# A change to a kernel

A Trainium2 kernel in raw Bass. Each change is traced through the code before it is run; then its result is given, and at the end why.

## The inputs

From the reference program:

~~~python
D_MODEL = 1024
BATCH = 1
SEQ = 2048
DEPTH = 1
DEC_BATCH = 8
DEC_SEQ = 4
PAST_LEN = 4096
PAGE_SIZE = 128
R_HEADS = 8
R_HEAD_DIM = 64
R_WIDTH = R_HEADS * R_HEAD_DIM
DECAY_RANK = 64
ICLR_RANK = 64
SHIFT_WIDTH = 3 * R_WIDTH + DECAY_RANK + ICLR_RANK
GN_EPS = 64e-5
A_HEADS = 8
A_KV_HEADS = 2
A_HEAD_DIM = 64
A_WIDTH = A_HEADS * A_HEAD_DIM
A_GROUP = A_HEADS // A_KV_HEADS
KV_WIDTH = A_KV_HEADS * A_HEAD_DIM
IDX_HEADS = 8
IDX_DIM = 32
TOPK_MAX = 256
Q_BLOCK = 128
PLE_DIM = 256
RMS_EPS = 1e-6
SPLITS = (SHIFT_WIDTH, R_WIDTH, A_WIDTH, KV_WIDTH, KV_WIDTH, IDX_HEADS * IDX_DIM, IDX_DIM, IDX_HEADS, A_WIDTH, D_MODEL, D_MODEL)
N_IN_COLS = SHIFT_WIDTH + R_WIDTH + 2 * A_WIDTH + 2 * KV_WIDTH + IDX_HEADS * IDX_DIM + IDX_DIM + IDX_HEADS + 2 * D_MODEL
kernel_name = "rwkv7_dsa_gated_hybrid_step"
_drawn_inputs = setup_inputs
def setup_inputs(seed: int = 0) -> dict:
    key = jax.random.key(seed)
    ks = jax.random.split(key, 32)
    f32 = jnp.float32
    nrm = lambda i, shape, scale: jax.random.normal(ks[i], shape, f32) * scale
    n_pages = PAST_LEN // PAGE_SIZE
    n_used = DEC_BATCH * n_pages
    n_phys = (n_used * 5) // 4
    perm = jax.random.permutation(ks[0], n_phys)
    page_table = perm[:n_used].reshape(DEC_BATCH, n_pages).astype(jnp.int32)
    return {
        'x_prompt': nrm(1, (BATCH, SEQ, D_MODEL), 1.0),
        'x_sample': nrm(2, (DEC_BATCH, DEC_SEQ, D_MODEL), 1.0),
        'p_prompt': nrm(3, (DEPTH, BATCH, SEQ, PLE_DIM), 1.0),
        'p_sample': nrm(4, (DEPTH, DEC_BATCH, DEC_SEQ, PLE_DIM), 1.0),
        'state_rwkv': nrm(5, (DEPTH, DEC_BATCH, R_HEADS, R_HEAD_DIM, R_HEAD_DIM), 0.5),
        'state_shift': nrm(6, (DEPTH, DEC_BATCH, SHIFT_WIDTH), 1.0),
        'cache_kv': nrm(7, (DEPTH, n_phys, PAGE_SIZE, 2, A_KV_HEADS, A_HEAD_DIM), 1.0),
        'cache_idx_k': nrm(8, (DEPTH, n_phys, PAGE_SIZE, IDX_DIM), 1.0),
        'page_table': page_table,
        'g_pre': 1.0 + nrm(9, (DEPTH, D_MODEL), 0.1),
        'w_in': nrm(10, (DEPTH, D_MODEL, N_IN_COLS), D_MODEL ** -0.5),
        'mu_shift': jax.random.uniform(ks[11], (DEPTH, SHIFT_WIDTH), f32),
        'w0': nrm(12, (DEPTH, R_WIDTH), 0.5),
        'w2': nrm(13, (DEPTH, DECAY_RANK, R_WIDTH), DECAY_RANK ** -0.5),
        'a0': nrm(14, (DEPTH, R_WIDTH), 0.1),
        'a2': nrm(15, (DEPTH, ICLR_RANK, R_WIDTH), ICLR_RANK ** -0.5),
        'k_k': 1.0 + nrm(16, (DEPTH, R_WIDTH), 0.1),
        'k_a': 1.0 + nrm(17, (DEPTH, R_WIDTH), 0.1),
        'r_k': nrm(18, (DEPTH, R_HEADS, R_HEAD_DIM), 0.1),
        'lnx_g': 1.0 + nrm(19, (DEPTH, R_WIDTH), 0.1),
        'lnx_b': nrm(20, (DEPTH, R_WIDTH), 0.01),
        'w_out_rwkv': nrm(21, (DEPTH, R_WIDTH, D_MODEL), R_WIDTH ** -0.5),
        'w_out_dsa': nrm(22, (DEPTH, A_WIDTH, D_MODEL), A_WIDTH ** -0.5),
        'w_out': nrm(23, (DEPTH, D_MODEL, D_MODEL), D_MODEL ** -0.5),
        'g_post': 1.0 + nrm(24, (DEPTH, D_MODEL), 0.1),
        'w_ple': nrm(25, (DEPTH, PLE_DIM, D_MODEL), PLE_DIM ** -0.5),
        'w_ple_gate': nrm(26, (DEPTH, D_MODEL, D_MODEL), D_MODEL ** -0.5),
    }
def setup_inputs(seed=0):
    import zlib
    import numpy as np
    out = dict(_drawn_inputs(seed))
    spreads = {}
    factors = {'k_k': 2.72, 'lnx_b': 8.0}
    for name, (base, spread) in spreads.items():
        noise = np.random.default_rng([zlib.crc32(name.encode()), seed]).standard_normal(out[name].shape)
        drawn = base * np.exp(spread * noise) if base else spread * noise
        out[name] = __import__('jax').numpy.asarray(drawn.astype(out[name].dtype))
    for name, factor in factors.items():
        out[name] = (out[name] * factor).astype(out[name].dtype)
    return out
~~~

## The kernel

This version passes the check below. Parts that the changes do not touch are left out, as marked.

~~~python
import concourse.bass as bass
import concourse.mybir as mybir
import numpy as np
from contextlib import ExitStack
F32 = mybir.dt.float32
BF16 = mybir.dt.bfloat16
I32 = mybir.dt.int32
U8 = mybir.dt.uint8
ALU = mybir.AluOpType
ACT = mybir.ActivationFunctionType
AX = mybir.AxisListType
D, T, PL = 1024, 2048, 256
SB, ST, PAST, PAGE = 8, 4, 4096, 128
NS = SB * ST
RH, HD, RW, SHIFT = 8, 64, 512, 1664
AH, KVH, G = 8, 2, 4
# ... lines 17 to 19 left out
P = 128
KD = D // P
NT = T // P
TG = T // 512
HT_W = T + NS
CG, CW = 5, HT_W // 5
# ... lines 26 to 48 left out
        self.eng, self.sem, self.n = eng, sem, 0
# ... lines 50 to 63 left out
class Stage:
# ... lines 65 to 69 left out
    def __exit__(self, *a):
        done = self.ctx.__exit__(*a)
# ... lines 72 to 74 left out
    def sb(self, name, shape, dt=F32):
        return self.ctx.enter_context(self.nc.sbuf_tensor(f"{self.name}_{name}", shape, dt))
    def ps(self, name, shape=(P, 512), dt=F32):
        return self.ctx.enter_context(self.nc.psum_tensor(f"{self.name}_{name}", list(shape), dt))
    def sem(self, name):
        self.used.append(self.nc.alloc_semaphore(f"{self.name}_{name}"))
# ... lines 81 to 90 left out
NA, NBB = len(A_BLOCKS), len(B_BLOCKS)
# ... lines 92 to 103 left out
    for _, _, width in index_units():
        for _ in range(2):
# ... lines 106 to 110 left out
def stage_front(nc, t, k, h_t, z_t, z_s, w_idx, w_idx_s, scores, part):
    NPG = PAST // PAGE
    NPH = t["cache_idx_k"].shape[1]
    with Stage(nc, "fro") as s:
# ... lines 115 to 138 left out
        wcol, sel = s.sb("wcol", [P, 2]), s.sb("sel", [P, 2, NS])
# ... lines 140 to 149 left out
        ssq_ok, rms_ok, rstd_ok, scaled, turned, put = (s.sem(n) for n in ("ssq_ok", "rms_ok", "rstd_ok", "scaled", "turned", "put"))
# ... lines 151 to 174 left out
        def load_w(eng, dst, j, sem):
            col, width = block_columns(j)
# ... lines 177 to 289 left out
        def _(pe):
# ... lines 291 to 307 left out
            for g in range(CG):
                pe.wait_ge(put, 2 * min(NT + 1, -(-CW * (g + 1) // P)))
                for i, j in enumerate(A_BLOCKS):
                    e, width = NA * g + i, block_columns(j)[1]
# ... lines 312 to 405 left out
        def _(act):
# ... lines 407 to 422 left out
            def evict(e, j, g):
                width = block_columns(j)[1]
# ... lines 425 to 477 left out
            for u, (b, sl, width) in enumerate(index_units()):
                for four in range(2):
                    for r in range(4):
# ... lines 481 to 483 left out
                        act.activation(rel[m % 8][:, 0:width], wk[m % 6][:, 0:width], ACT.Relu).then_inc(relued, 1)
# ... lines 485 to 487 left out
            total = CG * (NA + NBB)
            for i in range(3):
                act.wait_ge(stored[i], 16 * len(range(i, total, 3)))
        @block.vector
        def _(dve):
# ... lines 493 to 498 left out
            def invert(n):
                m = size(n)
                dve.wait_ge(rms_ok, n + 1)
                dve.reciprocal(rstd[0:m, n:n + 1], rms[0:m, n:n + 1]).then_inc(rstd_ok, 1)
            invert(0)
            for n in range(NT + 1):
# ... lines 505 to 507 left out
                dve.wait_ge(turned, n + 1)
# ... lines 509 to 539 left out
            for g in range(2):
                dve.tensor_scalar(sel[:, g, :], sel[:, g, :], wcol[:, g:g + 1], None, ALU.mult).then_inc(sel_ok, 1)
# ... lines 542 to 619 left out
            def mask(sc, n, th, left):
                chain.link(dve.tensor_scalar(tie[:, 0:n], sc, th, None, ALU.is_equal))
                chain.link(dve.tensor_tensor_scan(rank[:, 0:n], tie[:, 0:n], tie[:, 0:n], 0.0, ALU.add, ALU.max))
                chain.link(dve.scalar_tensor_tensor(tie[:, 0:n], rank[:, 0:n], left, tie[:, 0:n], ALU.is_le, ALU.mult))
                chain.link(dve.scalar_tensor_tensor(sc, sc, th, tie[:, 0:n], ALU.is_gt, ALU.add))
                chain.link(dve.tensor_scalar(sc, sc, -1.0, -LOW, ALU.add, ALU.mult))
# ... lines 626 to 646 left out
class RwkvFeatures:
# ... lines 648 to 696 left out
    def inverse_norm(self, dve, it):
        dve.wait_ge(self.f_sqrt, it + 1)
        dve.reciprocal(self.norm[:, :, :], self.norm[:, :, :]).then_inc(self.f_inv, 1)
# ... lines 700 to 718 left out
    def squash(self, act, it):
        act.wait_ge(self.f_xs, it + 1)
        act.activation(self.tza[0:64, :], self.xs[0:64, 12, :], ACT.Tanh).then_inc(self.f_tanh, 1)
        act.activation(self.tza[64:P, :], self.xs[64:P, 12, :], ACT.Copy).then_inc(self.f_tanh, 1)
# ... lines 723 to 752 left out
class GroupNorm:
    def __init__(self, s, k, m):
        self.k, self.m = k, m
        E = [P, 4, m]
        self.y, self.ysq, self.mean, self.gate, self.gth, self.bias = (
            s.sb("g_" + n, E) for n in ("y", "ysq", "mean", "gate", "gth", "bias"))
# ... lines 759 to 773 left out
    def half_tanh(self, act, it, zg):
        act.activation(self.gth[:, :, :], zg, ACT.Tanh, scale=0.5).then_inc(self.g_th, 1)
        act.wait_ge(self.g_th, it + 1)
        act.activation(self.gth[:, :, :], self.gth[:, :, :], ACT.Copy, scale=0.5).then_inc(self.g_half, 1)
# ... lines 778 to 783 left out
    def silu(self, dve, it, zg):
        dve.wait_ge(self.g_half, it + 1)
        dve.scalar_tensor_tensor(self.gate[:, :, :], self.gth[:, :, :], 0.5, zg, ALU.add, ALU.mult).then_inc(self.g_sil, 1)
# ... lines 787 to 791 left out
    def inverse(self, dve, it):
        dve.wait_ge(self.g_std, it + 1)
        dve.reciprocal(self.mean[:, :, :], self.mean[:, :, :]).then_inc(self.g_inv, 1)
    def add_bias(self, eng, it, bonus):
        eng.tensor_tensor(self.bias[:, :, :], bonus, self.par("lnx_b"), ALU.add).then_inc(self.g_bias, 1)
    def finish(self, eng, it, out):
        y = self.y[:, :, :]
        eng.wait_ge(self.g_inv, it + 1)
        eng.tensor_tensor(y, y, self.mean[:, :, :], ALU.mult).then_inc(self.g_n, 1)
        eng.wait_ge(self.g_n, it + 1)
        eng.tensor_tensor(y, y, self.par("lnx_g"), ALU.mult).then_inc(self.g_g, 1)
        eng.wait_ge(self.g_g, it + 1)
        eng.wait_ge(self.g_bias, it + 1)
        eng.tensor_tensor(y, y, self.bias[:, :, :], ALU.add).then_inc(self.g_b, 1)
        eng.wait_ge(self.g_b, it + 1)
        eng.wait_ge(self.g_sil, it + 1)
        eng.tensor_tensor(out, y, self.gate[:, :, :], ALU.mult).then_inc(self.g_out, 1)
# ... lines 809 to 812 left out
def stage_rwkv(nc, t, k, z_t, y_t):
    C = 32
    NC = P // C
    BLK = 2 * NC
    with Stage(nc, "rwk") as s:
        E = [P, 4, P]
# ... lines 819 to 825 left out
        zg = [s.sb(f"zg{i}", E) for i in range(2)]
# ... lines 827 to 832 left out
        kb, kbz = (s.sb(n, [P, 2, 4, P]) for n in ("kb", "kbz"))
# ... lines 834 to 850 left out
        y_2, g_th, gate, y_out = (s.sb(n, E) for n in ("y_2", "g_th", "gate", "y_out"))
# ... lines 852 to 856 left out
        x1_ok, pm_ok, mixed, tanhed, kr_ok, squared, k_summed, clamped = (
            s.sem(n) for n in ("x1_ok", "pm_ok", "mixed", "tanhed", "kr_ok", "squared", "k_summed", "clamped"))
# ... lines 859 to 878 left out
        h_w0, h_a0, h_ka, c_ka, _, h_b = (half[:, i, :] for i in range(6))
# ... lines 880 to 900 left out
        def _(sp):
            sp.dma_start(w2a2[0:64, :], t["w2"][0]).then_inc(loaded, 16)
            sp.dma_start(w2a2[64:P, :], t["a2"][0]).then_inc(loaded, 16)
            for m in range(NT + 4):
# ... lines 905 to 915 left out
                if e >= 0:
                    if e >= 2:
                        sp.wait_ge(gate_ok, e - 1)
                    sp.dma_start(zg[e % 2][:, :, :], g_rows[:, :, e * P + 1:e * P + 1 + P]).then_inc(zg_in[e % 2], 16)
# ... lines 920 to 928 left out
        def _(pool):
# ... lines 930 to 959 left out
            def receptance(m):
# ... lines 961 to 964 left out
                pool.tensor_tensor(rk[:, :, :], xs[m % 2][:, 0:4, :], kb[:, 0, :, :], ALU.mult).then_inc(rk_ok, 1)
# ... lines 966 to 979 left out
            def put_out(e):
# ... lines 981 to 984 left out
                pool.tensor_tensor(y_out[:, :, :], y_2[:, :, :], gate[:, :, :], ALU.mult).then_inc(y_out_ok, 1)
# ... lines 986 to 1015 left out
        def _(pe):
            def low_rank(m):
                pe.wait_ge(tanhed, m + 1)
# ... lines 1019 to 1085 left out
            def square(m, r):
# ... lines 1087 to 1094 left out
                for b in range(BLK):
                    for p in range(4):
                        w = rows(p)
                        if r == 0:
                            src, at = low[w, b, :], slice(64 * b, 64 * b + C)
                        elif r < 4:
                            src, at = ta[r % 2][w, b, :, :].rearrange("p i c -> p (i c)"), slice(64 * b, 64 * b + 64)
                        else:
                            src, at = ta[r % 2][w, b, 1, :], slice(64 * b + C, 64 * b + 64)
# ... lines 1104 to 1173 left out
            for n in ROUNDS:
                loop, inverse, features = there(n), there(n + 1), there(n + 2)
# ... lines 1176 to 1233 left out
        def _(act):
# ... lines 1235 to 1244 left out
            def squash(m):
# ... lines 1246 to 1248 left out
                act.activation(tza[:, :], xs[m % 2][0:64, 12, :], ACT.Tanh).then_inc(tanhed, 1)
# ... lines 1250 to 1295 left out
            def spread_norms(m):
# ... lines 1297 to 1299 left out
                act.activation(rnb[:, :, :], nrm[:, :, None].to_broadcast([P, 8, HD]), ACT.Copy).then_inc(rnb_ok, 1)
            def take_values(m):
# ... lines 1302 to 1304 left out
                act.activation(v_tok[m % 3][:, :, :], xx[:, 0, :].rearrange("p (c f) -> p c f", c=NC), ACT.Copy).then_inc(v_ok, 1)
            def take_keys(m):
# ... lines 1307 to 1309 left out
                act.activation(k_tok[m % 2][:, :, :], xx[:, 1, :].rearrange("p (c f) -> p c f", c=NC), ACT.Copy).then_inc(k_ok, 1)
            def take_rates(m):
                act.wait_ge(b_turned, m + 1)
                act.activation(b_tok[m % 2][:, :, :], xx[:, 1, :].rearrange("p (c f) -> p c f", c=NC), ACT.Copy, scale=-0.5).then_inc(b_ok, 1)
# ... lines 1314 to 1317 left out
            def take_bonus(m):
# ... lines 1319 to 1321 left out
                act.activation(flat(bs[:, :, :]), xx[:, 0, :], ACT.Copy, scale=0.5).then_inc(bs_ok, 1)
            def take_q(n, c):
                m = NC * n + c
                act.wait_ge(q_ok, m + 1)
                act.activation(q_tok[m % 2][:, :, :], qy[:, :, 0:64], ACT.Copy).then_inc(q_copied, 1)
            def take_y(n, c):
# ... lines 1328 to 1331 left out
                act.activation(y_tok[n % 2][:, c, :, :], qy[:, :, 128:192], ACT.Copy).then_inc(y_copied, 1)
# ... lines 1333 to 1340 left out
            def gate_tanh(e):
# ... lines 1342 to 1344 left out
                act.activation(g_th[:, :, :], zg[e % 2][:, :, :], ACT.Tanh, scale=0.5).then_inc(gth_ok, 1)
            act.wait_ge(set_up, 1)
            for n in ROUNDS:
                loop, inverse, features, inputs, norm = there(n), there(n + 1), there(n + 2), there(n + 3), there(n - 1)
# ... lines 1349 to 1403 left out
            act.activation(s_out[:, :, :], xx[0:HD, 0, :].rearrange("p (a c) -> p a c", a=4), ACT.Copy).then_inc(s_copied, 1)
        @block.vector
        def _(dve):
# ... lines 1407 to 1447 left out
            def invert(m):
                dve.wait_ge(rooted, m + 1)
                dve.reciprocal(nrm[:, :], nrm[:, :]).then_inc(inverted, 1)
            def unit_key(m):
# ... lines 1452 to 1460 left out
                dve.scalar_tensor_tensor(kb[:, 1, :, :], th_a[:, :, :], 1.0, kk[:, :, :], ALU.add, ALU.mult).then_inc(kka_ok, 1)
            def mixed_key(m):
# ... lines 1463 to 1465 left out
                dve.tensor_tensor(kb[:, 0, :, :], xs[m % 2][:, 4:8, :], mix[:, :, :], ALU.mult).then_inc(kx_ok, 1)
# ... lines 1467 to 1481 left out
            def mask(m):
                dve.wait_ge(grammed, m + 1)
                if m >= 2:
                    dve.wait_ge(y_ok, NC * (m - 1))
                for e in range(2):
                    dve.tensor_tensor(gram[m % 2][:, e, :, :, :, :].rearrange("p c i a t -> p c (i a t)"),
                                      zz[:, e, :].rearrange("p (c t) -> p c t", c=NC), mask4[:, None, :].to_broadcast([P, NC, P]), ALU.mult)\
                       .then_inc(masked, 1)
# ... lines 1490 to 1540 left out
            def invert_y(e):
                dve.wait_ge(dev_ok, e + 1)
                dve.reciprocal(y_var[:, :], y_var[:, :]).then_inc(idev_ok, 1)
# ... lines 1544 to 1555 left out
            def gate_y(e):
# ... lines 1557 to 1559 left out
                dve.scalar_tensor_tensor(gate[:, :, :], g_th[:, :, :], 1.0, zg[e % 2][:, :, :], ALU.add, ALU.mult).then_inc(gate_ok, 1)
            for n in ROUNDS:
                loop, inverse, features, inputs, norm = there(n), there(n + 1), there(n + 2), there(n + 3), there(n - 1)
# ... lines 1563 to 1622 left out
class MergeWeights:
    def __init__(self, nc, t, ctx):
        def sb(name, shape):
            return ctx.enter_context(nc.sbuf_tensor(name, shape, F32, side="right"))
# ... lines 1627 to 1631 left out
    def load(self, eng):
        for w, name in ((self.wr, "w_out_rwkv"), (self.wd, "w_out_dsa"), (self.wo, "w_out"), (self.wp, "w_ple"),
                        (self.wg, "w_ple_gate")):
            eng.dma_start(w[:, :, :], self.t[name][0].rearrange("(c p) d -> p c d", p=P)).then_inc(self.in_sbuf, 16)
        eng.dma_start(self.g_post[:, :], self.t["g_post"].to_broadcast([P, D])).then_inc(self.in_sbuf, 16)
def stage_merge(nc, t, k, z_t, z_s, y_t, y_s, weights):
    GROUPS = [(2 * g, 2 * g + 1) for g in range(7)] + [(14, NT), (15,)]
    SAMPLE = NT
    ORDER = [q for g in GROUPS for q in g]
    NG = len(GROUPS)
    W = 2 * P
    with Stage(nc, "mrg") as s:
# ... lines 1644 to 1650 left out
        sq, x2, th, y = s.sb("sq", [P, D], BF16), s.sb("x2", [P, D]), s.sb("th", [P, D]), s.sb("y", [P, D])
# ... lines 1652 to 1657 left out
        o_ok, sq_ok, rms_ok, inv_ok, half, n_ok, x2_ok = (s.sem(n) for n in ("o_ok", "sq_ok", "rms_ok", "inv_ok", "half", "n_ok", "x2_ok"))
# ... lines 1659 to 1675 left out
        def beside(i):
            for g, tiles in enumerate(GROUPS):
                if ORDER[i] in tiles and g + 1 < NG:
                    at, n = tiles.index(ORDER[i]), KD // len(tiles)
# ... lines 1680 to 1776 left out
        def _(act):
# ... lines 1778 to 1790 left out
            for i, tile in enumerate(ORDER):
# ... lines 1792 to 1804 left out
                act.activation(p_t[:, :, 0:n], pw[:, 0:2 * n].rearrange("p (c n) -> p c n", c=2), ACT.Copy).then_inc(p_c, 1)
# ... lines 1806 to 1808 left out
                act.activation(x_t[:, :, 0:n], pg[:, 0:KD * n].rearrange("p (c n) -> p c n", c=KD), ACT.Copy).then_inc(xt_c, 1)
# ... lines 1810 to 1814 left out
                act.activation(th[0:n, :], pg[0:n, :], ACT.Tanh, scale=0.5).then_inc(th_ok, 1)
        @block.vector
        def _(dve):
# ... lines 1818 to 1834 left out
            def give(i):
# ... lines 1836 to 1838 left out
                dve.scalar_tensor_tensor(th[0:n, :], th[0:n, :], 1.0, pw[0:n, :], ALU.add, ALU.mult).then_inc(s_ok, 1)
# ... lines 1840 to 1842 left out
                dve.scalar_tensor_tensor(y[0:n, :], th[0:n, :], 0.5, x2[0:n, :], ALU.mult, ALU.add).then_inc(out_ok, 1)
# ... lines 1844 to 1846 left out
            for i, tile in enumerate(ORDER):
# ... lines 1848 to 1852 left out
                dve.reciprocal(rstd[0:n, 1:2], rstd[0:n, 0:1]).then_inc(inv_ok, 1)
                dve.wait_ge(inv_ok, i + 1)
# ... lines 1855 to 1868 left out
def stage_rwkv_sample(nc, t, k, z_s, y_s, weights):
    with Stage(nc, "rws") as s:
        sc = nc.dram_tensor("rws_sc", [SB * RH, 6 * ST * HD], F32).ap()
# ... lines 1872 to 1875 left out
        before = s.sb("before", [SB, SHIFT])
        prev, cur = s.sb("prev", [P, 13, NS]), s.sb("cur", [P, 13, NS])
        zg = s.sb("zg", [P, 4, NS])
# ... lines 1879 to 1889 left out
        ld, st_in, ready, shifted, shift_c, turned, tok_ok, sc_ok, q_in, stepped, yt_ok, y_in, yturn, outs = (
            s.sem(n) for n in ("ld", "st_in", "ready", "shifted", "shift_c", "turned", "tok_ok", "sc_ok", "q_in", "stepped",
# ... lines 1892 to 1926 left out
        E = [P, 32, HD]
# ... lines 1928 to 1942 left out
        def _(pe):
# ... lines 1944 to 1955 left out
            for i, (n, p, src) in enumerate(quantities()):
                if i >= 4:
                    pe.wait_ge(tok_ok, i - 3)
                pe.transpose(pb[0:NS, 512 * (i % 4):512 * (i % 4) + P], src, k.ident[:, :]).then_inc(turned, 1)
# ... lines 1960 to 1966 left out
        def _(act):
# ... lines 1968 to 1971 left out
            for i, (n, p, _) in enumerate(quantities()):
                act.wait_ge(turned, i + 1)
# ... lines 1974 to 1981 left out
        def _(dve):
# ... lines 1983 to 1990 left out
            dve.tensor_copy(by_seq(zg[:, :, :]), z_s[:, Z_GR:Z_GR + 4, :, 1:5]).then_inc(packed, 1)
# ... lines 1992 to 2029 left out
def stage_sample_bias(nc, t, k, part, bias):
    QK = PAST // 4
    with Stage(nc, "sbi") as s:
# ... lines 2033 to 2036 left out
        def _(dve):
            chain = Chain(dve, step)
            at = [slice(NS * g, NS * g + NS) for g in range(4)]
# ... lines 2040 to 2051 left out
def stage_sample_attend(nc, t, k, z_s, bias, y_s):
    NPG = PAST // PAGE
    NPH = t["cache_kv"].shape[1]
    BUFS = 3
    GP = NPG // 4
    SHARE = (slice(0, 3), slice(3, 6), slice(6, 8))
    with Stage(nc, "sat") as s:
        table = s.sb("table", [1, SB * NPG], I32)
        kv = [s.sb(f"kv{i}", [P, NPG, 2 * P]) for i in range(BUFS)]
        kt = s.sb("kt", [P, NPG, P])
        qd, qf, sel = s.sb("qd", [P, SB, 4, NS]), s.sb("qf", [P, SB, ST, KVH, G]), s.sb("sel", [P, SB * ST, AH])
        v_new = s.sb("v_new", [ST, SB, P])
        prob, prob_n = [s.sb(f"prob{i}", [P, GP, 4, 32]) for i in range(2)], [s.sb(f"prob_n{i}", [P, ST]) for i in range(2)]
        pt, pt_n = s.sb("pt", [P, GP, P]), s.sb("pt_n", [ST, P])
# ... lines 2066 to 2070 left out
        zg, th, gate = s.sb("zg", [P, 4, NS]), s.sb("th", [P, 4, NS]), s.sb("gate", [P, 4, NS])
        ps, tp, po, end = s.ps("ps", [P, 4, 512]), s.ps("tp", [P, 1024]), s.ps("po"), s.ps("end")
        tab_in, vn_in, made, set_up, step = s.sem("tab_in"), s.sem("vn_in"), s.sem("made"), s.sem("set_up"), s.sem("step")
        kv_in = [[s.sems(f"kv_in{i}{g}", 3) for g in range(4)] for i in range(BUFS)]
        turned, biased, scored, peaked, exped, exp_n, flipped, flip_n, copied, weighed, kept = (
            s.sem(n) for n in ("turned", "biased", "scored", "peaked", "exped", "exp_n", "flipped", "flip_n", "copied", "weighed", "kept"))
        m_turned, peak_ok, spread, w_ok, all_w, joined, o_ok, o_turned, tanhed, gated = (
            s.sem(n) for n in ("m_turned", "peak_ok", "spread", "w_ok", "all_w", "joined", "o_ok", "o_turned", "tanhed", "gated"))
# ... lines 2079 to 2082 left out
        def load_pages(eng, b, who):
            i, mine = b % BUFS, SHARE[who]
            if b >= BUFS:
                eng.wait_ge(weighed, b - BUFS + 1)
                eng.wait_ge(turned, 4 * (b - BUFS) + 4)
            for g in range(4):
                at = [GP * g + a for a in range(mine.start, mine.stop)]
# ... lines 2090 to 2107 left out
        def _(pe):
            def weigh(b):
                i = b % BUFS
                pe.wait_ge(exped, b + 1)
                pe.wait_ge(exp_n, b + 1)
                if b:
                    pe.wait_ge(kept, b)
                pe.transpose(po[0:ST, 256:256 + P], prob_n[b % 2][:, :], k.ident[:, :]).then_inc(flip_n, 1)
                for x in range(GP):
                    last = pe.transpose(tp[:, P * x:P * x + P], prob[b % 2][:, x, :, :].rearrange("p k i -> p (k i)"), k.ident[:, :])
                    if x % 4 == 3:
                        last.then_inc(flipped, 1)
                pe.wait_ge(copied, 3 * b + 3)
                for x in range(GP):
                    for g in range(4):
                        pe.matmul(po[rows(g), 0:P], pt[:, x, rows(g)], kv[i][:, GP * g + x, P:2 * P], start=(x == 0),
                                  stop=(x == GP - 1 and g < 3), skip_group_check=True)
                pe.matmul(po[rows(3), 0:P], pt_n[:, rows(3)], v_new[:, b, :], start=False, stop=True, skip_group_check=True)\
                  .then_inc(weighed, 1)
            pe.wait_ge(set_up, 1)
            pe.wait_ge(vn_in, 16)
            for b in range(SB):
# ... lines 2130 to 2132 left out
                for n in range(4):
                    for g in range(4):
                        last = pe.matmul(ps[rows(g), n, 0:257], sel[rows(g), ST * b:ST * b + ST, :].rearrange("p t h -> p (t h)"),
                                         bias[rows(g), n, :], start=True, stop=False, skip_group_check=True)
                last.then_inc(biased, 1)
                if b:
                    weigh(b - 1)
                pe.wait_ge(biased, b + 1)
                for g in range(4):
                    pe.wait_ge(turned, 4 * b + g + 1)
                    for f in range(4):
                        for n in range(4):
                            pe.matmul(ps[rows(g), n, 0:256], qd[rows(n), b, f, :], kt[rows(n), GP * g:GP * g + GP, 32 * f:32 * f + 32],
                                      start=False, stop=(f == 3), skip_group_check=True)
                for n in range(ST):
                    last = pe.matmul(ps[rows(3), n, 256:257], qf[:, b, :, :, :].rearrange("p t v g -> p (t v g)"), z_s[:, Z_K, b, 1 + n:2 + n],
                                     start=False, stop=True, skip_group_check=True)
                last.then_inc(scored, 1)
            weigh(SB - 1)
            pe.wait_ge(peaked, SB)
            pe.transpose(end[0:SB, 0:P], most[:, :], k.ident[:, :]).then_inc(m_turned, 1)
            pe.wait_ge(peak_ok, 2)
            pe.matmul(end[:, 256:256 + SB], peaks[:, :, :].rearrange("b g q -> b (g q)"), k.ident[0:SB, 0:SB], start=True, stop=True)\
              .then_inc(spread, 1)
# ... lines 2157 to 2162 left out
            for b in range(SB):
                last = pe.transpose(po[:, NS * b:NS * b + NS], o_2[:, b, :, :].rearrange("q e d -> q (e d)"), k.ident[0:NS, 0:NS])
            last.then_inc(o_turned, 1)
        @block.scalar
        def _(act):
# ... lines 2168 to 2171 left out
            act.activation(th[:, :, :], zg[:, :, :], ACT.Tanh, scale=0.5).then_inc(tanhed, 1)
            for b in range(SB):
                act.wait_ge(peaked, b + 1)
                act.activation(prob[b % 2][:, :, :, :].rearrange("p x k i -> p k x i"), ps[:, :, 0:256].rearrange("p k (x i) -> p k x i", i=32),
                               ACT.Exp, bias=less[:, b:b + 1], scale=float(HD ** -0.5), accum_out=sum_a[:, b:b + 1]).then_inc(exped, 1)
                act.activation(prob_n[b % 2][:, :], ps[:, :, 256:257].rearrange("p k o -> p (k o)"), ACT.Exp, bias=less[:, b:b + 1],
                               scale=float(HD ** -0.5), accum_out=sum_b[:, b:b + 1]).then_inc(exp_n, 1)
                act.wait_ge(flip_n, b + 1)
                if b:
                    act.wait_ge(weighed, b)
                act.activation(pt_n[:, :], po[0:ST, 256:256 + P], ACT.Copy).then_inc(copied, 1)
                for h in range(2):
                    act.wait_ge(flipped, 2 * b + h + 1)
                    act.activation(pt[:, 4 * h:4 * h + 4, :].rearrange("p x c -> p (x c)"), tp[:, 512 * h:512 * h + 512], ACT.Copy).then_inc(copied, 1)
# ... lines 2186 to 2190 left out
        def _(dve):
            chain = Chain(dve, step)
            chain.mark(dve.tensor_copy(zg[:, :, :].rearrange("p j (b c) -> p j b c", c=ST), z_s[:, Z_GA:Z_GA + 4, :, 1:5]))
            chain.mark(dve.memset(qf[:], 0.0))
            chain.mark(dve.memset(qd[:], 0.0))
            for g in range(4):
                one = k.ident[rows(g), rows(g)]
                chain.mark(dve.tensor_copy(sel[rows(g), :, :], one[:, :, None].to_broadcast([32, NS, AH])))
                chain.mark(dve.tensor_copy(same[rows(g), :], one))
            chain.catch_up()
            for h in range(AH):
                v_, e = h // G, h % 2
                chain.mark(dve.tensor_copy(qf[64 * v_:64 * v_ + 64, :, :, v_, h % G], z_s[64 * e:64 * e + 64, Z_Q + h // 2, :, 1:5]))
                for f in range(2):
                    chain.mark(dve.tensor_copy(qd[0:32, :, 2 * v_ + f, h::AH], z_s[64 * e + 32 * f:64 * e + 32 * f + 32, Z_Q + h // 2, :, 1:5]))
# ... lines 2206 to 2214 left out
            def keep(b):
                dve.wait_ge(weighed, b + 1)
                dve.tensor_copy(parts[:, b, :], po[:, 0:P]).then_inc(kept, 1)
            for b in range(SB):
                for g in range(4):
# ... lines 2220 to 2223 left out
                    dve.transpose(kt[:, GP * g:GP * g + GP, :], kv[b % BUFS][:, GP * g:GP * g + GP, 0:P]).then_inc(turned, 1)
# ... lines 2225 to 2227 left out
                chain.link(dve.tensor_reduce(most[:, b:b + 1], ps[:, :, 0:257], AX.XY, ALU.max))
# ... lines 2229 to 2234 left out
            dve.wait_ge(spread, 1)
# ... lines 2236 to 2243 left out
            dve.wait_ge(tanhed, 1)
            dve.scalar_tensor_tensor(gate[:, :, :], th[:, :, :], 1.0, zg[:, :, :], ALU.add, ALU.mult).then_inc(gated, 1)
            dve.wait_ge(joined, 1)
            dve.reciprocal(inv[:, :], end[0:NS, 0:SB]).then_inc(o_ok, 1)
# ... lines 2248 to 2256 left out
            dve.wait_ge(gated, 1)
            for e in range(2):
                w = slice(64 * e, 64 * e + 64)
                chain.link(dve.tensor_tensor(y_s[1][w, :, :].rearrange("p a (b c) -> p a b c", c=ST),
                                             po[w, 0:SB * NS].rearrange("p (b c a e) -> p a b c e", b=SB, c=ST, e=2)[:, :, :, :, e],
                                             gate[w, :, :].rearrange("p a (b c) -> p a b c", c=ST), ALU.mult))
def attend_plan():
    pairs = [(n // 4, n % 4) for n in range(4 * NT)]
    slices = []
    slice_no = {}
    for n, (b, _) in enumerate(pairs):
        for sl in range(b // 4 + 1):
            slice_no[n, sl] = len(slices)
            slices.append((n, sl, 512 if sl < b // 4 else P * (b % 4 + 1)))
    units = []
    first_unit, last_unit = {}, {}
    for n, (b, hh) in enumerate(pairs):
        mine = [("turn", n, u) for u in range((b + 2) // 2)]
        if hh == 3:
            mine.insert(1, ("flip", n, 0))
            mine.insert(min(3, len(mine)), ("spread", n, 0))
        first_unit[n] = len(units)
        units += mine
        last_unit[n] = len(units) - 1
    by_vector = []
    for kind, n, u in units:
        nu = (pairs[n][0] + 2) // 2
        by_vector.append(kind != "turn" or (n % 2 == 0 if nu == 1 else 5 * u < 2 * nu))
    return pairs, slices, slice_no, units, first_unit, last_unit, by_vector
def stage_attend(nc, t, k, z_t, scores, y_t):
    with Stage(nc, "att") as s:
        AHEAD = 2
# ... lines 2289 to 2294 stand in the diff
        qt = [s.sb(f"qt{i}", [P, 4, P]) for i in range(2)]
        zg = [s.sb(f"zg{i}", [P, 4, P]) for i in range(2)]
# ... lines 2297 to 2311 stand in the diff
        turned, weighed, copied_v, copied_a = (s.sem(n) for n in ("turned", "weighed", "copied_v", "copied_a"))
        inv_ok, tanhed, gated, y_done, stored = s.sem("inv_ok"), s.sem("tanhed"), s.sem("gated"), s.sem("y_done"), s.sems("stored", 2)
        sel_step, sel_ok = s.sem("sel_step"), s.sem("sel_ok")
        block = s.block()
        scale = float(HD ** -0.5)
        q_rows = z_t[Z_Q:Z_Q + 4].rearrange("j (e d) c -> d (j e) c", e=2)
        g_rows = z_t[Z_GA:Z_GA + 4].rearrange("j (e d) c -> d (j e) c", e=2)
        y_rows = y_t[1].rearrange("j (e d) c -> d (j e) c", e=2)
        def slices_at(n, pos):
            if n + AHEAD >= NP:
                return []
# ... lines 2323 to 2328 stand in the diff
        @block.sync
        def _(sp):
            sp.dma_start(kt[:, :], z_t[Z_K, :, 1:1 + T]).then_inc(kv_in, 16)
            sp.dma_start(v[:, :, :], t["kv_prompt"].rearrange("l b (n p) a h d -> p (l b n) a (h d)", p=P)[:, :, 1, :])\
              .then_inc(kv_in, 16)
            for b in range(NT):
                cols = slice(b * P + 1, b * P + 1 + P)
                if b >= 2:
                    sp.wait_ge(scored, slice_no[4 * (b - 2) + 3, (b - 2) // 4] + 1)
                for e in range(2):
                    sp.dma_start(qt[b % 2][64 * e:64 * e + 64, :, :], q_rows[:, 4 * e:4 * e + 4, cols]).then_inc(q_in[b % 2], 16)
                if b >= 2:
                    sp.wait_ge(gated, b - 1)
                for e in range(2):
                    sp.dma_start(zg[b % 2][64 * e:64 * e + 64, :, :], g_rows[:, 4 * e:4 * e + 4, cols]).then_inc(zg_in[b % 2], 16)
        @block.gpsimd
        def _(pool):
            chain = Chain(pool, sel_step)
            chain.link(pool.memset(sel[:, :, :], 0.0))
            view = sel[:, :, :].rearrange("p h (v d) -> p h v d", v=2)
            pool.affine_select(out=view, in_=view, compare_op=ALU.not_equal, fill=1.0, base=0,
                               pattern=[[-1, 4], [-4, 2], [0, 64]], channel_multiplier=1).then_inc(sel_ok, 1)
            for b in range(NT):
                cols = slice(b * P, b * P + P)
                pool.wait_ge(y_done, b + 1)
                for e in range(2):
                    pool.dma_start(y_rows[:, 4 * e:4 * e + 4, cols], y_out[b % 2][64 * e:64 * e + 64, :, :]).then_inc(stored[b % 2], 16)
            for i in range(2):
                pool.wait_ge(stored[i], 32 * (NT // 2))
        @block.tensor
        def _(pe):
            def score(n, sl):
                b, hh = pairs[n]
                z = slice_no[n, sl]
# ... lines 2363 to 2373 stand in the diff
                pe.wait_ge(copied_v if by_vector[i] else copied_a, copy_no[i])
            def turn(i):
                _, n, u = units[i]
                if u == 0:
# ... lines 2378 to 2394 stand in the diff
                b, hh = pairs[n]
                copied(i)
                if hh == 0 and u == 0 and b >= 2:
                    pe.wait_ge(y_done, b - 1)
# ... lines 2399 to 2416 stand in the diff
                        flip(i)
# ... lines 2418 to 2431 stand in the diff
        @block.scalar
        def _(act):
            def exp(n):
                b, hh = pairs[n]
                act.wait_ge(topped, n + 1)
                if hh == 0 and b >= 2:
                    act.wait_ge(inv_ok, b - 1)
                for e in range(2):
                    row = seen[n % 3][e][:, 0:P * (b + 1)]
                    act.activation(row, row, ACT.Exp, bias=shift[n % 3][:, e:e + 1], scale=scale,
                                   accum_out=total[b % 2][:, 4 * e + hh:4 * e + hh + 1]).then_inc(expd, 1)
            exp(0)
            for n in range(NP):
                b, hh = pairs[n]
                if n + 1 < NP:
                    exp(n + 1)
                if hh == 0:
                    act.wait_ge(zg_in[b % 2], 32 * (b // 2) + 32)
                    if b:
                        act.wait_ge(gated, b)
                    act.activation(th[:, :], zg[b % 2][:, :, :].rearrange("p a c -> p (a c)"), ACT.Tanh, scale=0.5).then_inc(tanhed, 1)
                for i in range(first_unit[n], last_unit[n] + 1):
# ... lines 2454 to 2460 stand in the diff
                b, _ = pairs[n]
                z = slice_no[n, sl]
                width = slices[z][2]
                dve.wait_ge(scored, z + 1)
                if sl == 0 and n >= 3:
# ... lines 2466 to 2472 stand in the diff
                    return
                dve.wait_ge(s_read, 2 * z + 2)
# ... lines 2475 to 2516 stand in the diff
    z_t = nc.dram_tensor("z_t", [NB, P, T + 1], F32).ap()
    y_t = nc.dram_tensor("y_t", [2, 4, P, T], F32).ap()
    with ExitStack() as ctx:
        k = Constants()
        def const(name, shape, dt=F32):
            return ctx.enter_context(nc.sbuf_tensor(name, shape, dt))
        k.ident, k.identb, k.heads = const("ident", [P, P]), const("identb", [P, P], BF16), const("heads", [P, P])
        k.causal = const("causal", [P, 896], BF16)
        k.m_lt, k.m_le, k.m_gt = const("m_lt", [P, P]), const("m_le", [P, P]), const("m_gt", [P, P])
        k.s_lt, k.s_le, k.s_gt = const("s_lt", [P, P]), const("s_le", [P, P]), const("s_gt", [P, P])
        k.chunk_start = const("chunk_start", [P, 512])
        k.eps, k.gn_eps = const("eps", [P, 1]), const("gn_eps", [P, 1])
        k.param, k.one_ka = const("param", [P, NPAR]), const("one_ka", [P, 4])
        w_idx, w_idx_s = const("w_idx", [P, NT * IH]), const("w_idx_s", [NS, IH])
        z_s = const("z_s", [P, NB, SB, ST + 1])
        y_s = const("y_s0", [P, 4, NS]), const("y_s1", [P, 4, NS])
        model, wide = ExitStack(), ExitStack()
        h_t = model.enter_context(nc.sbuf_tensor("h_t", [P, KD, HT_W], F32, side="right"))
        part = wide.enter_context(nc.sbuf_tensor("part", [P, LQ], F32))
        scores = wide.enter_context(nc.sbuf_tensor("scores", [P, SCORE_W], F32))
        stage_front(nc, t, k, h_t, z_t, z_s, w_idx, w_idx_s, scores, part)
# ... lines 2538 to 2554 left out
def kernel(**inputs):
# ... lines 2556 to 2561 left out
    for name in INS:
        a = np.ascontiguousarray(inputs[name])
        arrays[f"in_{name}"] = a
        t[name] = nc.dram_tensor(f"in_{name}", a.shape, mb.dt.from_np(a.dtype), kind="ExternalInput").ap()
    for name, shape in OUTS:
        t[name] = nc.dram_tensor(f"out_{name}", shape, mb.dt.from_np(np.dtype("float32")), kind="ExternalOutput").ap()
# ... lines 2568 to 2570 left out
~~~

## The check

Each version is built for the chip and then run in the instruction-level simulator with its race detector on. The run must end, and the outputs must be finite and agree with the reference within bounds. A version can fail by a data race, a semaphore race, a deadlock, NaN or inf, wrong values, a read of memory that it has not written, or a refusal by the build. The simulator fills memory that was never written with NaN and refuses most reads of bytes that still belong to an earlier tile.

## Change 1, to the kernel above

~~~diff
--- before.py
+++ after.py
@@ -2289,6 +2289,14 @@
         pairs, slices, slice_no, units, first_unit, last_unit, by_vector = attend_plan()
         NP = len(pairs)
         copy_no = [sum(1 for w in by_vector[:i + 1] if w == by_vector[i]) for i in range(len(units))]
+        groups = [[0]]
+        for i in range(1, len(units)):
+            flipped = units[i][0] == "spread" and any(units[j][0] == "flip" for j in groups[-1])
+            if len(groups[-1]) < 4 and units[i][1] - units[groups[-1][0]][1] <= 1 and not flipped:
+                groups[-1].append(i)
+            else:
+                groups.append([i])
+        group_no = {i: j for j, group in enumerate(groups) for i in group}
         turn_no = [sum(1 for x in units[:i + 1] if x[0] == "turn") for i in range(len(units))]
         kt = s.sb("kt", [P, T])
         v = s.sb("v", [P, NT, P])
@@ -2297,15 +2305,15 @@
         th, gate, gate2 = s.sb("th", [P, 4 * P]), s.sb("gate", [P, 4 * P]), s.sb("gate2", [P, 4 * P])
         y_out = [s.sb(f"y_out{i}", [P, 4, P]) for i in range(2)]
         seen = [[s.sb(f"seen{i}{e}", [P, T]) for e in range(2)] for i in range(3)]
-        prob_t = [s.sb(f"prob_t{i}", [P, 512]) for i in range(4)]
+        prob_t = [s.sb(f"prob_t{i}", [P, 512]) for i in range(8)]
         top = [s.sb(f"top{i}", [P, 2, TG]) for i in range(3)]
         most = [s.sb(f"most{i}", [P, 2]) for i in range(3)]
         shift = [s.sb(f"shift{i}", [P, 2]) for i in range(3)]
         total = [s.sb(f"total{i}", [P, AH]) for i in range(2)]
         inverse, inv_t = s.sb("inverse", [P, AH]), s.sb("inv_t", [AH, P])
         sel = s.sb("sel", [AH, 4, P])
-        ps = [[s.ps(f"ps{i}{e}") for e in range(2)] for i in range(2)]
-        pt = [s.ps(f"pt{i}") for i in range(2)]
+        ps = [s.ps(f"ps{e}") for e in range(2)]
+        pt = [s.ps(f"pt{i}") for i in range(4)]
         po = [s.ps(f"po{i}") for i in range(2)]
         kv_in, q_in, zg_in = s.sem("kv_in"), s.sems("q_in", 2), s.sems("zg_in", 2)
         scored, s_read, reduced, topped, expd = (s.sem(n) for n in ("scored", "s_read", "reduced", "topped", "expd"))
@@ -2323,6 +2331,8 @@
             m = last_unit[n] - first_unit[n] + 1
             count = pairs[n + AHEAD][0] // 4 + 1
             return [sl for sl in range(count) if sl * m // count == pos]
+        def slices_beside(group):
+            return [(units[i][1] + AHEAD, sl) for i in group for sl in slices_at(units[i][1], i - first_unit[units[i][1]])]
         def blocks_of(n, u):
             b = pairs[n][0]
             return [kb for kb in (2 * u, 2 * u + 1) if kb <= b]
@@ -2363,11 +2373,11 @@
                 width = slices[z][2]
                 if sl == 0 and hh == 0:
                     pe.wait_ge(q_in[b % 2], 32 * (b // 2) + 32)
-                if z >= 2:
-                    pe.wait_ge(s_read, 2 * (z - 1))
+                if z:
+                    pe.wait_ge(s_read, 2 * z)
                 for e in range(2):
                     w = slice(64 * e, 64 * e + 64)
-                    last = pe.matmul(ps[z % 2][e][:, 0:width], qt[b % 2][w, hh, :], kt[w, 512 * sl:512 * sl + width],
+                    last = pe.matmul(ps[e][:, 0:width], qt[b % 2][w, hh, :], kt[w, 512 * sl:512 * sl + width],
                                      start=True, stop=True)
                 last.then_inc(scored, 1)
             def copied(i):
@@ -2378,17 +2388,17 @@
                     pe.wait_ge(expd, 2 * n + 2)
                 for e in range(2):
                     for a, kb in enumerate(blocks_of(n, u)):
-                        last = pe.transpose(pt[i % 2][:, 256 * e + P * a:256 * e + P * a + P], seen[n % 3][e][:, P * kb:P * kb + P],
+                        last = pe.transpose(pt[i % 4][:, 256 * e + P * a:256 * e + P * a + P], seen[n % 3][e][:, P * kb:P * kb + P],
                                             k.ident[:, :])
                 last.then_inc(turned, 1)
             def flip(i):
                 _, n, _ = units[i]
                 pe.wait_ge(inv_ok, n // 4 + 1)
-                pe.transpose(pt[i % 2][0:AH, 0:P], inverse[:, :], k.ident[:, :]).then_inc(turned, 1)
+                pe.transpose(pt[i % 4][0:AH, 0:P], inverse[:, :], k.ident[:, :]).then_inc(turned, 1)
             def spread(i, flipped):
                 copied(flipped)
                 for hh in range(4):
-                    last = pe.matmul(pt[i % 2][:, P * hh:P * hh + P], sel[:, hh, :], inv_t[:, :], start=True, stop=True)
+                    last = pe.matmul(pt[i % 4][:, P * hh:P * hh + P], sel[:, hh, :], inv_t[:, :], start=True, stop=True)
                 last.then_inc(turned, 1)
             def weigh(i):
                 _, n, u = units[i]
@@ -2399,18 +2409,18 @@
                 for a, kb in enumerate(blocks_of(n, u)):
                     for e in range(2):
                         last = pe.matmul(po[b % 2][64 * e:64 * e + 64, P * hh:P * hh + P], v[:, kb, 64 * e:64 * e + 64],
-                                         prob_t[i % 4][:, 256 * e + P * a:256 * e + P * a + P], start=(kb == 0), stop=(kb == b))
+                                         prob_t[i % 8][:, 256 * e + P * a:256 * e + P * a + P], start=(kb == 0), stop=(kb == b))
                 last.then_inc(weighed, 1)
             pe.wait_ge(kv_in, 32)
             pe.wait_ge(sel_ok, 1)
             for n in range(AHEAD):
                 score(n, 0)
             flipped = 0
-            for n in range(NP):
-                for i in range(first_unit[n], last_unit[n] + 1):
+            for j, group in enumerate(groups):
+                for i in group:
                     kind = units[i][0]
-                    if i >= 2:
-                        copied(i - 2)
+                    if i >= 4:
+                        copied(i - 4)
                     if kind == "turn":
                         turn(i)
                     elif kind == "flip":
@@ -2418,14 +2428,20 @@
                         flipped = i
                     else:
                         spread(i, flipped)
-                    for sl in slices_at(n, i - first_unit[n]):
-                        score(n + AHEAD, sl)
-                    if i and units[i - 1][0] == "turn":
-                        weigh(i - 1)
-            weigh(len(units) - 1) if units[-1][0] == "turn" else None
+                slices_left = slices_beside(group)
+                to_weigh = [i for i in groups[j - 1] if units[i][0] == "turn"] if j else []
+                while slices_left or to_weigh:
+                    if slices_left:
+                        score(*slices_left.pop(0))
+                    for _ in range(2):
+                        if to_weigh:
+                            weigh(to_weigh.pop(0))
+            for i in groups[-1]:
+                if units[i][0] == "turn":
+                    weigh(i)
         def room_in_prob_t(eng, i):
-            if i >= 4 and units[i - 4][0] == "turn":
-                eng.wait_ge(weighed, turn_no[i - 4])
+            if i >= 8 and units[i - 8][0] == "turn":
+                eng.wait_ge(weighed, turn_no[i - 8])
         def halves(ap, i):
             _, n, u = units[i]
             return ap.rearrange("p (e c) -> p e c", e=2)[:, :, 0:P * len(blocks_of(n, u))]
@@ -2454,7 +2470,7 @@
                     if not by_vector[i]:
                         act.wait_ge(turned, i + 1)
                         room_in_prob_t(act, i)
-                        act.activation(halves(prob_t[i % 4][:, :], i), halves(pt[i % 2][:, :], i), ACT.Copy).then_inc(copied_a, 1)
+                        act.activation(halves(prob_t[i % 8][:, :], i), halves(pt[i % 4][:, :], i), ACT.Copy).then_inc(copied_a, 1)
         @block.vector
         def _(dve):
             def mask(n, sl):
@@ -2466,7 +2482,7 @@
                     dve.wait_ge(turned, last_unit[n - 3] + 1)
                 c = score_slice(b) + 512 * sl
                 for e in range(2):
-                    dve.tensor_tensor_reduce(seen[n % 3][e][:, 512 * sl:512 * sl + width], ps[z % 2][e][:, 0:width],
+                    dve.tensor_tensor_reduce(seen[n % 3][e][:, 512 * sl:512 * sl + width], ps[e][:, 0:width],
                                              scores[:, c:c + width], 1.0, -3.4e38, ALU.add, ALU.max,
                                              accum_out=top[n % 3][:, e, sl:sl + 1]).then_inc(s_read, 1)
                 if sl < b // 4:
@@ -2475,42 +2491,54 @@
                 dve.tensor_reduce(most[n % 3][:, :], top[n % 3][:, :, 0:sl + 1], AX.X, ALU.max).then_inc(reduced, 1)
                 dve.wait_ge(reduced, n + 1)
                 dve.tensor_scalar(shift[n % 3][:, :], most[n % 3][:, :], -scale, None, ALU.mult).then_inc(topped, 1)
+            def spread_of(b):
+                return max(copy_no[i] for i in range(first_unit[4 * b + 3], last_unit[4 * b + 3] + 1) if units[i][0] == "spread")
             def finish(b):
                 dve.wait_ge(weighed, turn_no[last_unit[4 * b + 3]])
-                dve.wait_ge(copied_v, max(copy_no[i] for i in range(first_unit[4 * b + 3], last_unit[4 * b + 3] + 1)
-                                          if units[i][0] == "spread"))
+                dve.wait_ge(copied_v, spread_of(b))
                 if b >= 2:
                     dve.wait_ge(stored[b % 2], 32 * (b // 2))
                 dve.scalar_tensor_tensor(y_out[b % 2][:, :, :].rearrange("p a c -> p (a c)"), po[b % 2][:, :], 0.5, gate2[:, :],
                                          ALU.mult, ALU.mult).then_inc(y_done, 1)
+            def copy(i):
+                _, n, _ = units[i]
+                b, hh = pairs[n]
+                if i == first_unit[n]:
+                    if hh == 3:
+                        dve.wait_ge(expd, 2 * n + 2)
+                        dve.reciprocal(inverse[:, :], total[b % 2][:, :]).then_inc(inv_ok, 1)
+                    if hh == 1:
+                        dve.wait_ge(tanhed, b + 1)
+                        if b:
+                            dve.wait_ge(copied_v, spread_of(b - 1))
+                        dve.scalar_tensor_tensor(gate[:, :], th[:, :], 1.0, zg[b % 2][:, :, :].rearrange("p a c -> p (a c)"),
+                                                 ALU.add, ALU.mult).then_inc(gated, 1)
+                kind = units[i][0]
+                if by_vector[i]:
+                    dve.wait_ge(turned, i + 1)
+                if kind == "flip":
+                    dve.tensor_copy(inv_t[:, :], pt[i % 4][0:AH, 0:P]).then_inc(copied_v, 1)
+                elif kind == "spread":
+                    dve.wait_ge(gated, b + 1)
+                    dve.tensor_tensor(gate2[:, :], pt[i % 4][:, :], gate[:, :], ALU.mult).then_inc(copied_v, 1)
+                elif by_vector[i]:
+                    room_in_prob_t(dve, i)
+                    dve.tensor_copy(halves(prob_t[i % 8][:, :], i), halves(pt[i % 4][:, :], i)).then_inc(copied_v, 1)
             for n in range(AHEAD):
                 mask(n, 0)
-            for n in range(NP):
-                b, hh = pairs[n]
-                if hh == 3:
-                    dve.wait_ge(expd, 2 * n + 2)
-                    dve.reciprocal(inverse[:, :], total[b % 2][:, :]).then_inc(inv_ok, 1)
-                if hh == 1:
-                    dve.wait_ge(tanhed, b + 1)
-                    dve.scalar_tensor_tensor(gate[:, :], th[:, :], 1.0, zg[b % 2][:, :, :].rearrange("p a c -> p (a c)"),
-                                             ALU.add, ALU.mult).then_inc(gated, 1)
-                for i in range(first_unit[n], last_unit[n] + 1):
-                    kind = units[i][0]
-                    if by_vector[i]:
-                        dve.wait_ge(turned, i + 1)
-                    if kind == "flip":
-                        dve.tensor_copy(inv_t[:, :], pt[i % 2][0:AH, 0:P]).then_inc(copied_v, 1)
-                    elif kind == "spread":
-                        dve.wait_ge(gated, b + 1)
-                        dve.tensor_tensor(gate2[:, :], pt[i % 2][:, :], gate[:, :], ALU.mult).then_inc(copied_v, 1)
-                    elif by_vector[i]:
-                        room_in_prob_t(dve, i)
-                        dve.tensor_copy(halves(prob_t[i % 4][:, :], i), halves(pt[i % 2][:, :], i)).then_inc(copied_v, 1)
-                    for sl in slices_at(n, i - first_unit[n]):
-                        mask(n + AHEAD, sl)
-                    if i == first_unit[n] and hh == 0 and b:
-                        finish(b - 1)
-            finish(NT - 1)
+            done = 0
+            for j, group in enumerate(groups):
+                beside = slices_beside(group)
+                for i in group:
+                    copy(i)
+                for at in beside:
+                    mask(*at)
+                while done < NT - 1 and group_no[last_unit[4 * done + 3]] + 1 <= j:
+                    finish(done)
+                    done += 1
+            while done < NT:
+                finish(done)
+                done += 1
 class Constants:
     pass
 def build(nc, t):
~~~

### Trace

1. Hunks in order.
   - `groups` packs up to four consecutive units spanning at most two `n`, and puts a spread in a new group after a flip. `group_no` is its inverse.
   - `prob_t` goes from 4 to 8 buffers. `ps` goes from four tensors to two, `pt` from two to four.
   - `slices_beside(group)` collects the score slices due in a group.
   - `score` uses `ps[e]` and waits `s_read >= 2*z`. turn, flip and spread use `pt[i % 4]`; weigh uses `prob_t[i % 8]`.
   - PE loop: all turns of a group, then scores mixed with weighs of the previous group. `copied(i - 4)` replaces `copied(i - 2)`; the room wait moves to `i - 8`.
   - The ACT copy and the DVE mask take the new indices.
   - DVE loop: copies of a group, its masks, then `finish`. The gate write gains a `copied_v` wait.

2. Space. PSUM: ps 2 + pt 4 + po 2 = 8 banks of 2 KiB, against 4 + 2 + 2 before. SBUF grows by 4 x 2 KiB = 8 KiB. The stage's main tensors: kt 8, v 8, qt 4, zg 4, th/gate/gate2 6, y_out 4, seen 48, prob_t 16, sel 2, inv_t 0.5, about 100 KiB. `SCORE_W` is left out; triangular F32 scores would be 17408 x 4 = 68 KiB, and the constants roughly 15 to 20 KiB. That is below the roughly 208 KiB usable, though the exact total cannot be formed.

3. Groups by hand. Blocks 0 and 1 have one turn per n, and hh 3 gives turn, flip, spread. Units: 0..2 turn, 3 turn, 4 flip, 5 spread, 6..9 turn, 10 flip, 11 spread, 12 and 13 n=8, and so on. Groups: [0,1], [2,3,4], [5,6], [7,8], [9,10], [11,12,13], [14..17], [18,19,20], then 21 starts the next. All units appear once, in order.

4. Single-buffered `ps`. Does score z overwrite unread data? Mask z adds two to `s_read`, so masks 0..z-1 give 2z, exactly the wait. First trips: score 0 has no wait, and score 1 waits for 2, supplied by mask 0, which waits only on `scored >= 1`. Both engines use the same `slices_beside` list; slices ascend within n and n ascends, so z is in order. `scored` is on the e=1 matmul, and MATMULs complete in program order, so it covers e=0.

5. `pt[i % 4]`. The previous user is i-4, and PE waits `copied(i - 4)`, whose count is that unit's own on its engine. Both engines copy in ascending order. Units 0..3 have fresh banks. Flip and spread are copied by DVE and counted in `copy_no`. The banks are disjoint from the ones being read.

6. `prob_t[i % 8]`. If unit i-8 is a turn, the wait on `turn_no[i - 8]` covers its weigh. If it is a flip or spread, could weigh(i-16) still be reading? The copy waits `turned >= i+1`, and PE issued weigh(i-16) before turn i; in-order matmul completion covers it. Each weigh first waits for its own copy.

7. Does the room wait deadlock? With i in group j, that group starts at or after i-3 and group j-1 at or after i-7. So i-8 is in group j-2 or earlier, weighed in PE phase j-1 at the latest. Phase j-1 needs copies from j-2 and masks of j-1, and the DVE issues the latter before its copies of group j. No cycle.

8. Groups that straddle two n. Let group j hold n-1 and n. The turn of n waits `expd` for n, which needs mask n, listed beside n-2; n-2 lies wholly in groups up to j-1. ACT reaches `exp(n)` after its copies of n-2, already turned. An ACT copy of n also needs `exp(n+1)`, hence mask n+1 beside n-1, possibly in group j itself. Besides waits on the DVE's own earlier work, DVE copies in group j need only `turned`, room, earlier exps and, at hh 1, `tanhed`, so it reaches that mask. PE needs this ACT copy only from phase j+1. The order stays acyclic.

9. Flip inside a group. [2,3,4]: PE turns 2 and 3, then flip waits `inv_ok >= 1`. DVE copies 2, and at unit 3 waits `expd >= 8`. Mask 3 belongs beside n=1, in group 0, so exp(3) can run; the reciprocal follows and PE continues. A spread waits on the flip's copy, which needs only the flip's `turned`. `inverse` is rewritten only after the DVE waited for the earlier flip.

10. `seen[n % 3]`. Mask n at slice 0 waits `turned` for the last unit of n-3. That mask is beside n-2, so all units of n-3 are in this group or earlier, and PE turns the whole group before scoring. Reachable, and it also covers the old `shift` read by exp(n-3).

11. Gate at hh 1. `finish(b-1)` may now come later: unit 7 writes gate for block 1 in group 3, while finish(0) is at the end of group 3. Is spread(0)'s read of `gate` ordered? The new `copied_v >= spread_of(b - 1)` closes it, and that spread precedes it on the DVE, so no hang. `tanhed` needs exp(4b+1), whose masks stand beside 4b-1, in earlier groups.

12. `gate2`. finish(b-1) reads it and spread(b) rewrites it. finish(0) is in group 3, spread 1 (unit 11) in group 5. finish(1) is in group 6, spread 2 (unit 21) in group 8. The old cover through `gated` is gone for block 1, since gate now precedes finish. Between them, group 4 masks n=9 and waits `reduced >= 10`, a later DVE instruction's completion; group 7 masks n=13 likewise. The VectorE queue is strict FIFO, so those completions lie behind the finish. In block 15, finish(14) falls early in n=60, and the masks of 62 and 63 still follow before spread in n=63. Ordered.

13. `po` and finish. weigh at hh 0, u 0 waits `y_done >= b-1`, so finish(b-2), issued long before. finish(b) in phase g+1 waits weighs that PE performs in phase g+1; the masks of that phase precede finish on the DVE, so PE's scores are not held. The final group is weighed after the loop and finish(15) in the tail. Starts in one `po` bank stay sequential by n; the Trainium skill's PSUM page says a start clears bits, not data, so completed columns survive.

14. SP and Pool waits: block b+1's q load follows the wait `gated >= b-1`, the gate of block b-2, already passed when score asks for it. `stored` waits are unchanged.

15. Weighing: no fault was reached. The riskiest access is the `gate2` rewrite after the delayed `finish`, closed by `dve.wait_ge(reduced, n + 1)` in the intervening masks; next is the rewrite of `gate`, closed by the new `copied_v` wait. The remaining doubt is the unprinted SBUF total. The forecast is a pass.

Verdict before the run: it passes the check (chance of passing: 88 in 100).

### Result

The version passed the check. It also gave the right result on a Trainium2 chip.

## Why change 1 passed

A near version deadlocked:

~~~text
DeadlockException: Deadlock detected!
simulate(): machine quiescent with 30 timeline(s) still parked — deadlock:
  core 0 I-11088: parked on SemWait { wait: SyncWait { sync_type: semaphore, id: 105, ant_name: Some("att_scored"), wait_mode: sem_ge_imm, wait_value: Some(8), wait_reg: None }, receive_overhead_ns: 0 }
  core 0 I-11173: parked on SemWait { wait: SyncWait { sync_type: semaphore, id: 117, ant_name: Some("att_y_done"), wait_mode: sem_ge_imm, wait_value: Some(1), wait_reg: None }, receive_overhead_ns: 8 }
[cut]
~~~

From that version to this one:

~~~diff
--- before.py
+++ after.py
@@ -2292,5 +2292,6 @@
         groups = [[0]]
         for i in range(1, len(units)):
-            if len(groups[-1]) < 4 and units[i][1] - units[groups[-1][0]][1] <= 1:
+            flipped = units[i][0] == "spread" and any(units[j][0] == "flip" for j in groups[-1])
+            if len(groups[-1]) < 4 and units[i][1] - units[groups[-1][0]][1] <= 1 and not flipped:
                 groups[-1].append(i)
             else:
@@ -2529,11 +2530,7 @@
             for j, group in enumerate(groups):
                 beside = slices_beside(group)
-                for i in group[0:2]:
+                for i in group:
                     copy(i)
-                for at in beside[0:1]:
-                    mask(*at)
-                for i in group[2:]:
-                    copy(i)
-                for at in beside[1:]:
+                for at in beside:
                     mask(*at)
                 while done < NT - 1 and group_no[last_unit[4 * done + 3]] + 1 <= j:
~~~

The easiest place to break was the order of copies and masks on the Vector queue around flip and spread. Here `for i in group:` / `copy(i)` finishes before `for at in beside:` / `mask(*at)`, and `not flipped` puts a spread in a later group than its flip.

The near version lacked both. Its second group was [2, 3, 4, 5], with unit 4 the flip and unit 5 the spread. The tensor queue issues the whole group before its scores, and `spread` first waits in `copied(flipped)` for the copy of unit 4. The Vector queue ran `copy(2)` and `copy(3)` (for unit 3 only the reciprocal), then ran `mask(4, 0)`, which waits for `scored` 5, while only scores 0 to 3 had been issued. The copy of unit 4 stood behind that mask: a cycle.

The message fits. `att_scored` 8 is likely the sync queue before block 3's load, `slice_no[7, 0] + 1`, and `att_y_done` 1 the Pool queue before its first store. Both are bystanders; the pair in the cycle falls in the cut part or is not named.

By the code, either edit alone breaks this first cycle (not run). Copying the whole group first also keeps the reciprocal that posts `inv_ok` ahead of the group's masks. The rule comes from the code: an in-order queue must not wait for a score that sits behind its own later copy.

The trace in hindsight. Step 9 decided it: "A spread waits on the flip's copy, which needs only the flip's `turned`". Steps 7 and 8 add the order of masks and copies between groups. What step 9 left implicit, though step 1 lists the order, is that no mask of the flip's own group stands before the flip's copy in the Vector queue, the very point where the near version hung; step 15 named `gate2` as riskiest instead. The groups in step 3, the counts in steps 4, 9, 11 and 12, and the sum of about 100 KiB in step 2 recount correctly. Step 2 rested on the left-out `SCORE_W` and guessed constants; the build settles that doubt. The chip result agrees with the pass.

To carry over. When work is batched into groups on two in-order queues, check for each group that the consumer issues every copy the producer waits for inside the group before it waits for anything the producer issues only after the group. Do this by hand for a group where one unit depends on another, such as flip and spread.
